# A change to a kernel

A Trainium2 kernel in Tile for eight cores. Each change is traced through the code before it is run; then its result is given, and at the end why.

## The inputs

From the reference program:

~~~python
D_MODEL = 1024
BATCH = 1
SEQ = 256
DEPTH = 1
DEC_BATCH = 1
DEC_SEQ = 512
PAST_LEN = 128
HEAD_DIM = 64
N_Q_HEADS = 8
N_KV_HEADS = 2
GQA_GROUP = N_Q_HEADS // N_KV_HEADS
ATTN_WIDTH = N_Q_HEADS * HEAD_DIM
KV_WIDTH = N_KV_HEADS * HEAD_DIM
WINDOW = 128
BLOCK = 128
ROPE_DIM = HEAD_DIM // 4
ROPE_THETA = 500000.0
HYENA_WIDTH = D_MODEL // 2
HYENA_ORDER = 2
SHORT_CONV = 3
FILTER_EMB = 33
FILTER_HIDDEN = 64
N_DIRS = 2
FILTER_OUT = N_DIRS * HYENA_ORDER * HYENA_WIDTH
DECAY_PCT_SHORT = 0.3
DECAY_PCT_LONG = 1.5
DECAY_TARGET = 1e-2
DECAY_SHIFT = 0.05
D_FF = 4 * D_MODEL
NORM_EPS = 1e-6
Q_END = ATTN_WIDTH
K_END = Q_END + KV_WIDTH
V_END = K_END + KV_WIDTH
HY_END = V_END + (HYENA_ORDER + 1) * HYENA_WIDTH
IN_PROJ_WIDTH = HY_END + 2 * D_MODEL
NEG_INF = -1e30
kernel_name = 'hybrid_swa_hyena_adaln_encoder'
~~~

The reference program's inputs, by name, type and shape, before any split over the cores:

~~~text
x_prompt: bfloat16 [1, 256, 1024]
x_sample: bfloat16 [1, 512, 1024]
c_prompt: bfloat16 [1, 1024]
c_sample: bfloat16 [1, 1024]
w_ada: bfloat16 [1, 1024, 6144]
b_ada: bfloat16 [1, 6144]
norm1_g: bfloat16 [1, 1024]
w_in: bfloat16 [1, 1024, 4352]
attn_sink: bfloat16 [1, 8]
conv_w: bfloat16 [1, 3, 1536]
conv_b: bfloat16 [1, 1536]
filt_w1: bfloat16 [1, 33, 64]
filt_b1: bfloat16 [1, 64]
filt_freq1: bfloat16 [1, 64]
filt_w2: bfloat16 [1, 64, 64]
filt_b2: bfloat16 [1, 64]
filt_freq2: bfloat16 [1, 64]
filt_w3: bfloat16 [1, 64, 2048]
hyena_bias: bfloat16 [1, 2, 512]
w_attn_o: bfloat16 [1, 512, 1024]
w_hyena_o: bfloat16 [1, 512, 1024]
w_out: bfloat16 [1, 1024, 1024]
norm2_g: bfloat16 [1, 1024]
w_up: bfloat16 [1, 1024, 4096]
w_down: bfloat16 [1, 4096, 1024]
w_ada_final: bfloat16 [1024, 2048]
b_ada_final: bfloat16 [2048]
final_g: bfloat16 [1024]
~~~

## The kernel

This version passes the check below. Parts that the changes do not touch are left out, as marked.

~~~python
import math
from contextlib import ExitStack
import numpy as np
import ml_dtypes
from concourse import mybir, bass
from concourse.libnrt import PhysicalAddress, get_dma_mask_from_physical, logical_to_physical_core_id
FP = mybir.dt.float32
BF = mybir.dt.bfloat16
ACT = mybir.ActivationFunctionType
ALU = mybir.AluOpType
AX = mybir.AxisListType
ALLC = ("core_a", "core_b", "hbm")
G = [list(range(8))]
EPS = 1e-6
def bc(ap, dim, n):
    shp = list(ap.shape)
    shp[dim] = n
    return ap.broadcast_to(shp)
def input_shard_spec():
    return {
        "c_sample": (None, ALLC),
        "c_prompt": (None, ALLC),
        "w_ada": (None, ALLC, None),
        "w_ada_final": (ALLC, None),
        "w_up": (None, None, ALLC),
        "w_down": (None, ALLC, None),
    }
# ... lines 28 to 34 left out
    def part(a):
        return np.ascontiguousarray(a.reshape(4, 128, -1).transpose(1, 0, 2))
    fwd = np.stack([part(c[perm]), part(s[perm])], axis=1)
    inv = np.stack([part(c.T), part(s.T)], axis=1)
    def zfeat(L):
        tt = np.linspace(0.0, 1.0, L, dtype=np.float32)[:, None]
        w = (2.0 * math.pi * np.arange(L, dtype=np.float32)[:, None] / L).astype(np.float32)
        fr = np.linspace(1e-4, 15, 16, dtype=np.float32)[None, :]
        return np.concatenate([tt, np.cos(fr * w), -np.sin(fr * w)], axis=-1), tt
# ... lines 44 to 58 left out
    ident = np.eye(128, dtype=np.float32)
    qi = np.arange(128)[:, None]
    kj = np.arange(128)[None, :]
    mprev = np.where(kj >= qi, 0.0, -1e30)
    mnext = np.where(kj <= qi, 0.0, -1e30)
# ... lines 64 to 70 left out
def kernel(tc, ins, outs):
    nc = tc.nc
    T = _tables()
# ... lines 74 to 79 left out
    V, A, P, PE, S = nc.vector, nc.scalar, nc.gpsimd, nc.tensor, nc.sync
    SEQ = ((0, 0, 512), (1, 512, 256))
    def after(inst, other):
        tc.add_manual_dep(inst.ins, other.ins.name, mybir.DependencyInfo(mybir.DependencyClass.Sync, mybir.DependencyReason.DATA))
    ET = mybir.EngineType
    with ExitStack() as top, ExitStack() as stack:
# ... lines 86 to 91 left out
        pa_ = stack.enter_context(tc.psum_pool(name="pat", bufs=3))
        def st(shape, dt, name):
            return sb.tile(shape, dt, name=name)
        def s1(shape, dt, name):
            return pool1.tile(shape, dt, name=name)
        cT = st([128, 2], BF, "cT")
        wada = pool1.tile([128, 2048], BF, name="wada", tag="wa")
        xw = pool1.tile([128, 6, 1024], BF, name="xw", tag="xw")
        xin = [xw[:, i] for i in range(6)]
        misc = st([128, 512], BF, "misc")
        ident, mprev, mnext, swap = (misc[:, 128 * i:128 * i + 128] for i in range(4))
# ... lines 103 to 117 left out
        wG = s1([128, 8, 256], BF, "wG")
# ... lines 119 to 123 left out
        def xload(i, E):
            src = ins["x_sample"][0][128 * i:128 * i + 128] if i < 4 else ins["x_prompt"][0][128 * (i - 4):128 * (i - 3)]
            return E.dma_start(out=xin[i], in_=src)
# ... lines 127 to 139 left out
        P.dma_start(out=vrow[0:48, :], in_=ins["b_ada"].rearrange("o (g p) -> (o g) p", p=128))
        P.dma_start(out=vrow[48:56, :], in_=ins["norm1_g"].rearrange("o (g p) -> (o g) p", p=128))
# ... lines 142 to 144 left out
        HY = 768
# ... lines 146 to 187 left out
        warm = st([128, 1], FP, "warm")
        A.activation(warm[:], epst[:], ACT.Silu)
        m1a = st([128, 8, 32], FP, "m1a")
        m2a = s1([128, 8, 96], FP, "m2a")
        GT = st([128, 8, 2, 96], BF, "GT")
        AH = st([128, 8, 96], BF, "AH")
        cc = stack.enter_context(tc.collective(replica_groups=G, shared_outs=[m1a[:], m2a[:], GT[:], AH[:]], sems=5))
        sems = list(cc.sems)
        def send(cc, sem, dst, src, **kw):
            inc = cc.remote_dma_broadcast_einops(dst, src, remote_sem=sem, **kw)
            cc.wait_inc(sem, inc, acquire=[dst])
        AG = dict(repeat="R p f -> S p R f")
        A2A = dict(rearrange="R p S c -> S p R c")
        cs = st([128, 2], BF, "cs")
        def mods_send(w, n, al, sem, E):
            ps = pt.tile([128, n, 2], FP, name="mp", tag="t")
            for j in range(n):
                PE.matmul(ps[:, j], w[:, 128 * j:128 * j + 128], cs[:], start=True, stop=True)
            mine = st([128, 2 * n], FP, al.name + "m")
            cp = (V.tensor_copy if E is V else A.copy)(mine[:], ps[:].rearrange("p n c -> p (n c)"))
            send(cc, sem, al[:], mine[:], **AG)
            return cp
        def mods_sum(n, al):
            res = st([128, n, 2], FP, al.name + "s")
            V.tensor_reduce(res[:].rearrange("p n c -> p (n c)"), al[:].rearrange("p r f -> p f r"), AX.X, ALU.add)
            return res
        def bc2(ap):
            return bc(ap.unsqueeze(2), 2, 2)
# ... lines 216 to 219 left out
        def square(i, E, sl=slice(0, 1024), acc=None):
            sqj = wk.tile([128, 1024], BF, name="sqj", tag="sqj", bufs=2)
            acc = ssq[i] if acc is None else acc
            if E is V:
                V.scalar_tensor_tensor(sqj[:, sl], xin[i][:, sl], 1.0, xin[i][:, sl], ALU.mult, ALU.mult, accum_out=acc[:])
            else:
                A.activation(sqj[:, sl], xin[i][:, sl], ACT.Square, accum_out=acc[:])
        def scale_a(i):
            V.tensor_scalar(ssq[i][:], ssq[i][:], 1.0 / 1024, EPS, ALU.mult, ALU.add)
            P.tensor_tensor(rs1[i][:], ssq[i][:], mhalf[:], ALU.pow)
        def scale_b(i):
            V.tensor_scalar(xin[i], xin[i], rs1[i][:], None, ALU.mult)
        def flip(i):
            for k in range(8):
                o = xp[k // 2][:, k % 2, 128 * i:128 * i + 128] if i < 4 else xp[4 + k // 4][:, k % 4, 128 * (i - 4):128 * (i - 3)]
                PE.transpose(o, xin[i][:, 128 * k:128 * k + 128], ident)
        h = s1([128, 8, 768], BF, "h")
        def modulate(sq, k, E):
            t0, n = SEQ[sq][1:]
            src = xp[k // 2][:, k % 2, :] if sq == 0 else xp[4 + k // 4][:, k % 4, :]
            if E is V:
                V.tensor_scalar(h[:, k, t0:t0 + n], src, a1[:, k, sq:sq + 1], m1[:, k, sq:sq + 1], ALU.mult, ALU.add)
            else:
                A.activation(h[:, k, t0:t0 + n], src, ACT.Identity, scale=a1[:, k, sq:sq + 1], bias=m1[:, k, sq:sq + 1])
        MAGIC = 12582912.0
        HV = (slice(0, 384), slice(384, 768))
        fu = s1([64, 768], FP, "fu")
        fr = s1([64, 768], FP, "fr")
        def fpre(pairs):
            res = []
            for sl in HV:
                ps = pa_.tile([64, 384], FP, name="fp", tag="a")
                for i, (lhs, rhs) in enumerate(pairs):
                    PE.matmul(ps[:], lhs, rhs[:, sl], start=(i == 0), stop=(i == len(pairs) - 1))
                res.append(ps)
            return res
        def farg(ps, bi):
            for sl, p in zip(HV, ps):
                A.activation(fu[:, sl], p[:], ACT.Identity, scale=fs[:, bi + 1:bi + 2], bias=fb[:, bi:bi + 1])
        def fred(hv=HV, E=V):
            for sl in hv:
                E.tensor_scalar(fr[:, sl], fu[:, sl], MAGIC, MAGIC, ALU.add, ALU.subtract)
                E.tensor_tensor(fu[:, sl], fu[:, sl], fr[:, sl], ALU.subtract)
        def fsin(o, hv=HV):
            for sl in hv:
                A.activation(o[:, sl], fu[:, sl], ACT.Sin, scale=2 * math.pi * (1 - 2e-7))
        def proj(w, sq, order=range(8), late=False):
            t0, n = SEQ[sq][1:]
            ps = (pa_ if late else pt).tile([128, 512], FP, name="pj", tag="a" if late else "t")
            for i, k in enumerate(order):
                PE.matmul(ps[:, 0:n], w[:, k], h[:, k, t0:t0 + n], start=(i == 0), stop=(i == 7))
            return ps[:, 0:n]
        A.activation(cs[:], cT[:], ACT.Silu)
        square(0, A)
# ... lines 274 to 277 left out
        hot = pt.tile([128, 512], FP, name="hot", tag="t")
        for b in range(4):
            xp[b] = (px if b < 3 else pa_).tile([128, 2, 512], BF, name="xpa", tag="x" if b < 3 else "a")
        for _ in range(6):
            PE.matmul(hot[:], ident, misc[:], start=True, stop=True)
        scale_b(0)
        scale_a(2)
        scale_b(1)
        cp = mods_send(wada, 16, m1a, sems[0], V)
        after(gated, cp)
        flip(0)
        flip(1)
# ... lines 290 to 300 left out
        V.tensor_tensor(ssq[3][:], ssq[3][:], ssqh[:], ALU.add)
        scale_a(3)
        farg(f1, 0)
        vp = pt.tile([128, 56], BF, name="vp", tag="t")
        PE.transpose(vp[:], vrow[0:56, :], ident[0:56, 0:56])
        vec = st([128, 88], FP, "vec")
        scale_b(3)
        V.tensor_copy(vec[:, 0:56], vp[:])
        flip(3)
        h1 = s1([64, 768], FP, "fh1")
        fred(HV[:1], P)
        m1 = mods_sum(16, m1a)
        V.tensor_tensor(m1[:], m1[:], bc2(vec[:, 0:16]), ALU.add)
        a1 = st([128, 8, 2], FP, "a1")
        V.scalar_tensor_tensor(a1[:], m1[:, 8:16], 1.0, bc2(vec[:, 48:56]), ALU.add, ALU.mult)
        h1h = s1([64, 768], BF, "h1h")
        h1l = s1([64, 768], BF, "h1l")
        KO = (2, 0, 3, 1, 4, 5, 6, 7)
        for k in KO:
            modulate(0, k, A if k in (0, 1, 6) else V)
        pA0 = proj(wA, 0, KO)
        cvp = pa_.tile([128, 8], BF, name="cvp", tag="a")
        PE.transpose(cvp[0:64, 0:4], cvr[:, 0, :], ident[0:4, 0:4])
        PE.transpose(cvp[64:128, 0:4], cvr[:, 2, :], ident[0:4, 0:4])
        PE.transpose(cvp[:, 4:8], cvr[:, 0:2, :].rearrange("t g c -> t (g c)"), ident[0:4, 0:4])
        pC0 = proj(wC, 0)
        square(5, A)
        fred(HV[1:], V)
# ... lines 329 to 347 left out
        for b in range(2):
            xp[4 + b] = px.tile([128, 4, 256], BF, name="xpb", tag="x")
# ... lines 350 to 352 left out
        for i in range(3):
            V.tensor_scalar(dg[:, i], ident, cv[:, i:i + 1], None, ALU.mult)
        fred()
        h2f = s1([64, 768], BF, "fh2")
        KP = (0, 4, 1, 5, 2, 6, 3, 7)
        for k in KP:
            modulate(1, k, V if k > 3 else A)
        fsin(h2f)
        pB0 = proj(wB, 0)
        uB = s1([128, 768], BF, "uB")
        A.copy(uB[:, 0:512], pB0)
        A.activation(warm[0:64], h2f[:, 0:1], ACT.Exp)
        ah = st([128, 8, 96], BF, "ah")
        cC = s1([128, 770], BF, "cC")
        pr = slice(64, 128)
        def conv_c(a, n):
            d = cC[pr, a:a + n]
            A.activation(d, uC[pr, a + 1:a + 1 + n], ACT.Identity, scale=cv[pr, 5:6], bias=cv[pr, 7:8])
            V.scalar_tensor_tensor(d, uC[pr, a:a + n], cv[pr, 4:5], d, ALU.mult, ALU.add)
            V.scalar_tensor_tensor(d, uC[pr, a + 2:a + 2 + n], cv[pr, 6:7], d, ALU.mult, ALU.add)
        taps = pool1.tile([128, 6, 256], BF, name="taps", tag="wa")
        def tap(j2):
            ps = pa_.tile([128, 2, 256], FP, name="tp", tag="a")
            for jj in range(2):
                j = 2 * j2 + jj
                PE.matmul(ps[:, jj], h2f[:, 128 * j:128 * j + 128], w3pm[:].rearrange("h a b -> h (a b)"), start=True, stop=True)
            V.tensor_tensor(taps[:, 2 * j2:2 * j2 + 2].rearrange("p j (g c) -> p j g c", c=64),
                            ps[:].rearrange("p j (g c) -> p j g c", c=64),
                            bc(dec[:, 2 * j2:2 * j2 + 2].unsqueeze(2), 2, 4), ALU.mult)
        xv = s1([128, 6, 128], BF, "xv")
        def conv_mm(js):
            xvp = px.tile([128, 4, 128], FP, name="xvp", tag="x")
            a, b_ = js[0], js[-1] + 1
            for j in js:
                for i in range(3):
                    b = 256 * (j % 2) + j // 2 + i if j < 4 else 514 + 128 * (j - 4) + i
                    src = uA[:, b:b + 256 - j // 2:2] if j < 4 else uA[:, b:b + 128]
                    PE.matmul(xvp[:, j - a], src, dg[:, i], start=(i == 0), stop=(i == 2))
            V.tensor_tensor(xv[:, a:b_].rearrange("p j (g c) -> p j g c", g=2), xvp[:, 0:b_ - a].rearrange("p j (g c) -> p j g c", g=2),
                            bc(cbr[:, 0:3:2, :].unsqueeze(1), 1, b_ - a), ALU.add)
        hb = [wk.tile([128, 128], FP, name="hb", tag="hb") for _ in range(2)]
# ... lines 394 to 409 left out
        O = [st([96, 7, 512], BF, f"O{i}") for i in range(2)]
        for o in O:
            P.memset(o[:], 0.0)
        wad2 = pool1.tile([128, 6144], BF, name="wad2", tag="xw")
        S.dma_start(out=wad2[:, 0:2048], in_=ins["w_ada"][0][:, 2048:4096])
        S.dma_start(out=wad2[:, 2048:4096], in_=ins["w_ada"][0][:, 4096:6144])
        S.dma_start(out=wad2[:, 4096:6144], in_=ins["w_ada_final"][:, :])
        S.dma_start(out=wo[0:64], in_=ins["w_attn_o"][0].rearrange("(r p) n -> p r n", p=64))
        S.dma_start(out=wo[64:128], in_=ins["w_hyena_o"][0].rearrange("(r p) n -> p r n", p=64))
        S.dma_start(out=x96[0:64, :], in_=ins["x_sample"][0][bass.ds(pid * 64, 64), :])
        S.dma_start(out=x96[64:96, :], in_=ins["x_prompt"][0][bass.ds(pid * 32, 32), :])
        wout_l = []
        for i in range(2):
            wout_l.append(S.dma_start(out=wout[:, 4 * i:4 * i + 4], in_=ins["w_out"][0][512 * i:512 * i + 512].rearrange("(k p) n -> p k n", p=128)))
        spec = s1([128, 2, 6, 128], BF, "spec")
        def spectra(s0, nj, nk, j0, k0, N):
            for cs_ in (1, 0):
                ps = px.tile([128, 512], FP, name="sp", tag="x")
                for kc in range(nk):
                    for j in range(nj):
                        PE.matmul(ps[:, 128 * kc:128 * kc + 128], fwdT[:, cs_, j, 128 * kc:128 * kc + 128],
                                  taps[:, j0 + j, 128 * cs_:128 * cs_ + 128], start=(j == 0), stop=(j == nj - 1))
                src = ps[:, 0:128 * nk].rearrange("p (k c) -> p k c", c=128)
                if cs_:
                    A.activation(spec[:, 1, k0:k0 + nk], src, ACT.Copy, scale=2.0 / N)
                else:
                    V.scalar_tensor_tensor(spec[:, 0, k0:k0 + nk], src, 2.0 / N, bc(hb[s0][:].unsqueeze(1), 1, nk), ALU.mult, ALU.add)
        def forward(rhs):
            U = []
            for c_ in range(2):
                u = px.tile([128, 6, 64], FP, name="U", tag="x")
                for kc in range(6):
                    nj, j0, kk = (4, 0, kc) if kc < 4 else (2, 4, kc - 4)
                    for j in range(nj):
                        PE.matmul(u[:, kc], fwdT[:, c_, j, 128 * kk:128 * kk + 128], rhs(j0 + j),
                                  start=(j == 0), stop=(j == nj - 1))
                U.append(u)
            return U
        def multiply(U, o):
            t1 = wk.tile([128, 2, 6, 64], BF, name="t1", tag="t1")
            t2 = wk.tile([128, 2, 6, 64], BF, name="t2", tag="t2")
            Y = wk.tile([128, 2, 6, 64], BF, name="Y", tag="Y")
            for c_ in range(2):
                V.tensor_tensor(t1[:, c_], U[c_][:], spec[:, 0, :, 64 * o:64 * o + 64], ALU.mult)
                V.tensor_tensor(t2[:, c_], U[c_][:], spec[:, 1, :, 64 * o:64 * o + 64], ALU.mult)
            V.tensor_tensor(Y[:, 0], t1[:, 0], t2[:, 1], ALU.subtract)
            V.tensor_tensor(Y[:, 1], t1[:, 1], t2[:, 0], ALU.add)
            return Y
        qT = s1([64, 768], BF, "qT")
        kT = s1([64, 768], BF, "kT")
        swt = s1([128, 768], BF, "swt")
        def swap_mm(sq):
            t0, n = SEQ[sq][1:]
            sw = pt.tile([128, 512], FP, name="sw", tag="t")
            PE.matmul(sw[:, 0:n], swap, uB[:, t0:t0 + n], start=True, stop=True)
            return sw[:, 0:n]
        def rotate(sq, sw):
            t0, n = SEQ[sq][1:]
            sl = slice(t0, t0 + n)
            V.tensor_tensor(swt[:, sl], sw, rope[:, 1, sl], ALU.mult)
            V.tensor_tensor(uB[:, sl], uB[:, sl], rope[:, 0, sl], ALU.mult)
            V.tensor_tensor(qT[:, sl], uB[0:64, sl], swt[0:64, sl], ALU.add)
            V.tensor_tensor(kT[:, sl], uB[64:128, sl], swt[64:128, sl], ALU.add)
        att = {}
        def blocks_of(i):
            lo, hi = (0, 4) if i < 4 else (4, 6)
            return [b for b in (i - 1, i, i + 1) if lo <= b < hi]
        def att_a(i):
            bl = blocks_of(i)
            w = 128 * len(bl)
            sc = pa_.tile([128, 512], FP, name="sc", tag="a")
            for bi, b in enumerate(bl):
                o = sc[:, 128 * bi:128 * bi + 128]
                PE.matmul(o, qT[:, 128 * i:128 * i + 128], kT[:, 128 * b:128 * b + 128], start=True, stop=(b == i))
                if b != i:
                    PE.matmul(o, ident, mprev if b < i else mnext, start=False, stop=True)
            mx = wk.tile([128, 1], FP, name="mx", tag="mx", bufs=4)
            V.tensor_reduce(mx[:], sc[:, 0:w], AX.X, ALU.max)
            nm = wk.tile([128, 1], FP, name="nm", tag="nm", bufs=4)
            V.tensor_scalar(nm[:], mx[:], -0.125, nsink[:], ALU.mult, ALU.min)
            e = wk.tile([128, 384], BF, name="e", tag="e", bufs=4)
            esum = wk.tile([128, 1], FP, name="esum", tag="esum", bufs=4)
            A.activation(e[:, 0:w], sc[:, 0:w], ACT.Exp, bias=nm[:], scale=0.125, accum_out=esum[:])
            es = wk.tile([128, 1], FP, name="es", tag="es", bufs=4)
            A.activation(es[:], nm[:], ACT.Exp, bias=sink_f[:])
            att[i] = (sc, e, es, esum, bl, w)
        def att_b(i):
            sc, e, es, esum, bl, w = att[i]
            V.tensor_tensor(es[:], es[:], esum[:], ALU.add)
            V.reciprocal(es[:], es[:])
            V.tensor_scalar(e[:, 0:w], e[:, 0:w], es[:], None, ALU.mult)
        def att_c(i):
            sc, e, es, esum, bl, w = att[i]
            ep = sc[:].bitcast(BF)[:, 0:384]
            for bi in range(len(bl)):
                PE.transpose(ep[:, 128 * bi:128 * bi + 128], e[:, 128 * bi:128 * bi + 128], ident)
            eT = wk.tile([128, 384], BF, name="eT", tag="eT", bufs=4)
            A.copy(eT[:, 0:w], ep[:, 0:w])
            att[i] += (eT,)
        def att_d(i):
            sc, e, es, esum, bl, w, eT = att[i]
            oc = sc[0:64, 384:512]
            for bi, b in enumerate(bl):
                PE.matmul(oc, vT[:, b], eT[:, 128 * bi:128 * bi + 128], start=(bi == 0), stop=(bi == len(bl) - 1))
            if i < 4:
                A.copy(ah[0:64, 2 * i:2 * i + 2, 0:64], oc.rearrange("p (s c) -> p s c", c=64))
            else:
                A.copy(ah[0:64, 4 * (i - 4):4 * (i - 3), 64:96], oc.rearrange("p (s c) -> p s c", c=32))
        gt = [wk.tile([128, 8, 96], BF, name="g", tag="g") for _ in range(2)]
        def gate(q, sq):
            ps = proj(wG[:, :, 128 * q:128 * q + 128], sq, late=q == 1)
            CSq = (slice(0, 64), slice(64, 96))[sq]
            A.activation(gt[q][:, :, CSq], ps.rearrange("p (s c) -> p s c", s=8), ACT.Tanh, scale=0.5)
        def gate_send(q):
            ts = V.tensor_scalar(gt[q][:], gt[q][:], 0.5, 0.5, ALU.mult, ALU.add)
            send(cc, sems[3 + q], GT[:, :, q], gt[q][:], **A2A)
            return ts
        vT = s1([128, 6, 64], BF, "vT")
        def flip_v(js):
            vtp = pt.tile([128, 4, 64], BF, name="vtp", tag="t")
            for i, j in enumerate(js):
                b = 1 + 128 * j if j < 4 else 515 + 128 * (j - 4)
                PE.transpose(vtp[:, i], uC[0:64, b:b + 128], ident[0:64, 0:64])
            A.copy(vT[:, js[0]:js[-1] + 1], vtp[:, 0:len(js)])
        sw0 = swap_mm(0)
        rotate(0, sw0)
# ... lines 536 to 542 left out
        spectra(1, 2, 2, 4, 4, 512)
        vp2 = pt.tile([128, 32], BF, name="vp2", tag="t")
        PE.transpose(vp2[:], vrow2[:], ident[0:32, 0:32])
        U0 = forward(lambda j: xv[:, j, 64:128])
        Y0 = multiply(U0, 0)
        V.tensor_copy(vec[:, 56:88], vp2[:])
        att_a(0)
        att_a(1)
        att_a(2)
        yp = px.tile([128, 6, 64], FP, name="yp", tag="x")
        for j in range(6):
            cols = slice(256 * (j % 2) + (j // 2 if j < 4 else 0), 256 * (j % 2) + 256, 2)
            ks = [(c_, kc) for kc in range(4 if j < 4 else 2) for c_ in range(2)]
            for i, (c_, kc) in enumerate(ks):
                PE.matmul(yp[:, j], invT[:, c_, kc, cols], Y0[:, c_, kc if j < 4 else kc + 4], start=(i == 0), stop=(i == len(ks) - 1))
        z1 = s1([128, 6, 64], BF, "z1")
        V.tensor_tensor(z1[:], yp[:], xv[:, :, 0:64], ALU.mult)
        gate(0, 1)
        att_b(0)
        att_b(1)
        att_b(2)
        U1 = forward(lambda j: z1[:, j])
        Y1 = multiply(U1, 1)
        att_c(0)
        att_c(1)
        att_c(2)
        att_d(0)
        att_d(1)
        att_d(2)
        att_a(3)
        att_a(4)
        att_a(5)
        cp2 = mods_send(wad2, 48, m2a, sems[1], A)
        after(wout_l[1], cp2)
        zp = [px.tile([128, 512], FP, name="zp", tag="x") for _ in range(2)]
        for i in range(8):
            PE.matmul(zp[0][64:128, :], Y1[:, i % 2, i // 2], invT[:, i % 2, i // 2, :], start=(i == 0), stop=(i == 7))
        for i in range(4):
            PE.matmul(zp[1][64:128, 0:256], Y1[:, i % 2, 4 + i // 2], invT[:, i % 2, i // 2, 0:512:2], start=(i == 0), stop=(i == 3))
        att_b(3)
# ... lines 583 to 586 left out
        att_c(5)
        V.tensor_tensor(ah[64:128, :, 0:64], zp[0][64:128, :].rearrange("p (s c) -> p s c", c=64),
                        cC[64:128, 0:512].rearrange("p (s c) -> p s c", c=64), ALU.mult)
        V.tensor_tensor(ah[64:128, :, 64:96], zp[1][64:128, 0:256].rearrange("p (s c) -> p s c", c=32),
                        cC[64:128, 514:770].rearrange("p (s c) -> p s c", c=32), ALU.mult)
        gate(0, 0)
        att_d(3)
        att_d(4)
        att_d(5)
        send(cc, sems[2], AH[:], ah[:], **A2A)
        gate_send(0)
        xrp = pa_.tile([128, 8, 96], BF, name="xrp", tag="a")
        for k in range(8):
            PE.transpose(xrp[:, k], x96[:, 128 * k:128 * k + 128], ident[0:96, 0:96])
        gate(1, 0)
        m2 = mods_sum(48, m2a)
        V.tensor_tensor(m2[:, 0:32], m2[:, 0:32], bc2(vec[:, 16:48]), ALU.add)
        V.tensor_tensor(m2[:, 32:48], m2[:, 32:48], bc2(vec[:, 72:88]), ALU.add)
        for o, gcol in ((16, 56), (40, 64)):
            V.tensor_scalar(m2[:, o:o + 8], m2[:, o:o + 8], 1.0, None, ALU.add)
            V.tensor_tensor(m2[:, o:o + 8], m2[:, o:o + 8], bc2(vec[:, gcol:gcol + 8]), ALU.mult)
        m2b = st([128, 48, 2], BF, "m2b")
        V.tensor_copy(m2b[:], m2[:])
        mga = st([128, 8, 2], FP, "mga")
        V.tensor_tensor(mga[:], m2[:, 0:8], m2[:, 16:24], ALU.mult)
        mk = st([2, 4], FP, "mk")
        V.tensor_scalar(mk[:, 0:2], ident[0:2, 0:2], 1.0 / 1024, None, ALU.mult)
        V.tensor_scalar(mk[:, 2:4], ident[0:2, 0:2], EPS, None, ALU.mult)
        def table(src, name):
            t = st([128, 8, 96], FP, name)
            A.copy(t[:, :, 0:64], bc(src[:, :, 0:1], 2, 64))
            A.copy(t[:, :, 64:96], bc(src[:, :, 1:2], 2, 32))
            return t
        xT = st([128, 8, 96], FP, "xT")
        V.tensor_copy(xT[:], xrp[:])
        tA2 = table(m2[:, 16:24], "tA2")
        gate(1, 1)
        gl = gate_send(1)
        A.activation(warm[0:64], gt[1][0:64, 0, 95:96], ACT.Sqrt)
        tGA = table(mga, "tGA")
        XA = st([128, 8, 96], FP, "XA")
        V.tensor_tensor(XA[:], xT[:], tA2[:], ALU.mult)
        brow = st([2, 512], BF, "brow")
        shrow = st([2, 1024], BF, "shrow")
        bcol = st([128, 4, 2], BF, "bcol")
        stack.close()
        pool3 = stack.enter_context(tc.sbuf_pool(name="ph3", bufs=1, reuse_waits="tile"))
        p4 = stack.enter_context(tc.psum_pool(name="p4", bufs=4))
        p2 = stack.enter_context(tc.psum_pool(name="p2", bufs=2))
        pq = stack.enter_context(tc.psum_pool(name="pq", bufs=2))
        def s3(shape, dt, name):
            return pool3.tile(shape, dt, name=name)
        wup = s3([128, 8, 512], BF, "wup")
        wup_l = S.dma_start(out=wup[:], in_=ins["w_up"][0].rearrange("(k p) n -> p k n", p=128))
        after(wup_l, gl)
        wdn = s3([128, 4, 1024], BF, "wdn")
        wdn_l = S.dma_start(out=wdn[:], in_=ins["w_down"][0].rearrange("(k p) n -> p k n", p=128))
        H2 = [s3([128, 8, n, 96], BF, f"H2{i}") for i, n in enumerate((1, 1, 2, 2, 2))]
        HK = ((0, 0), (1, 0), (2, 0), (2, 1), (3, 0), (3, 1), (4, 0), (4, 1))
        stdA = s3([2, 8, 96], BF, "stdA")
        Ds = [s3([128, 8, 2, 64], BF, f"Ds{i}") for i in range(4)]
        Dp = [s3([128, 8, 4, 32], BF, f"Dp{i}") for i in range(2)]
        shared = H2 + [stdA] + Ds + Dp + O
        cc = stack.enter_context(tc.collective(replica_groups=G, shared_outs=[t[:] for t in shared], sems=16))
        sems = list(cc.sems)
        def rows(dst, cols):
            rp = pq.tile([2, 512], FP, name="rp", tag="q")
            for m in range(4):
                PE.matmul(rp[:, 128 * m:128 * m + 128], cols(m), ident, start=True, stop=True)
            A.copy(dst, rp[:])
        GTv = GT[:].rearrange("p r q c -> p (r q) c")
        mgb = []
        for hf in range(2):
            pa = p4.tile([128, 4, 96], FP, name="pa", tag="s")
            ph = p4.tile([128, 4, 96], FP, name="ph", tag="s")
            for mm in range(4):
                m = 4 * hf + mm
                for r in range(8):
                    for ps, p0 in ((pa, 0), (ph, 64)):
                        PE.matmul(ps[:, mm], wo[p0:p0 + 64, r, 128 * m:128 * m + 128], AH[p0:p0 + 64, r], start=(r == 0), stop=(r == 7))
            mg = s3([128, 4, 96], BF, f"mg{hf}")
            mg2 = s3([128, 4, 96], BF, f"mh{hf}")
            mb = s3([128, 4, 96], BF, f"mb{hf}")
            V.tensor_tensor(mg[:], pa[:], GTv[:, 4 * hf:4 * hf + 4], ALU.mult)
            V.tensor_tensor(mg2[:], ph[:], GTv[:, 8 + 4 * hf:12 + 4 * hf], ALU.mult)
            V.tensor_tensor(mb[:], mg[:], mg2[:], ALU.add)
            mgb.append(mb)
        tG1 = table(m2[:, 0:8], "tG1")
        tG2 = table(m2[:, 24:32], "tG2")
        tAF = table(m2[:, 40:48], "tAF")
        for hf in range(2):
            rows(shrow[:, 512 * hf:512 * hf + 512], lambda m: m2b[:, 32 + 4 * hf + m])
        po = [p2.tile([128, 2, 96], FP, name="po", tag="p") for _ in range(2)]
        po += [p4.tile([128, 2, 96], FP, name="po", tag="s") for _ in range(2)]
        for m in range(8):
            for k in range(4):
                PE.matmul(po[m // 2][:, m % 2], wout[:, k, 128 * m:128 * m + 128], mgb[0][:, k], start=(k == 0 and m % 2 == 0), stop=False)
        x2 = s3([128, 8, 96], FP, "x2")
        pos = s3([128, 8, 96], FP, "pos")
        for c in range(4):
            for m in (2 * c, 2 * c + 1):
                for k in range(4, 8):
                    PE.matmul(po[c][:, m % 2], wout[:, k, 128 * m:128 * m + 128], mgb[1][:, k - 4], start=False, stop=(k == 7 and m % 2 == 1))
            sl = slice(2 * c, 2 * c + 2)
            ga = wk.tile([128, 2, 96], FP, name="ga", tag="ga")
            V.tensor_tensor(ga[:], po[c][:], tGA[:, sl], ALU.mult)
            A.copy(pos[:, sl], po[c][:])
            xa = s3([128, 2, 96], BF, f"xa{c}")
            if c == 0:
                for i in range(2):
                    V.tensor_tensor(xa[:, i], ga[:, i], XA[:, i], ALU.add)
                    send(cc, sems[i], H2[i][:, :, 0], xa[:, i], **AG)
            else:
                last = V.tensor_tensor(xa[:], ga[:], XA[:, sl], ALU.add)
                send(cc, sems[c + 1], H2[c + 1][:].rearrange("p r k c -> p r (k c)"), xa[:].rearrange("p k c -> p (k c)"), **AG)
        bps = pq.tile([128, 4, 2], FP, name="bps", tag="q")
        for m in range(4):
            for k in range(8):
                PE.matmul(bps[:, m], wup[:, k, 128 * m:128 * m + 128], m2b[:, 8 + k], start=(k == 0), stop=(k == 7))
        V.tensor_copy(bcol[:], bps[:])
        after(wdn_l, last)
        sq2 = s3([128, 8, 96], BF, "sq2")
        for sl in (slice(0, 4), slice(4, 8)):
            V.tensor_tensor(x2[:, sl], pos[:, sl], tG1[:, sl], ALU.mult)
            V.tensor_tensor(x2[:, sl], x2[:, sl], xT[:, sl], ALU.add)
            A.activation(sq2[:, sl], x2[:, sl], ACT.Square)
        us = [p4.tile([128, 512], FP, name="us", tag="s") for _ in range(4)]
        up = [p2.tile([128, 2, 256], FP, name="upp", tag="p") for _ in range(2)]
        def up_mm(k, m, sq):
            h_, o = HK[k]
            w = wup[:, k, 128 * m:128 * m + 128]
            if sq == 0:
                PE.matmul(us[m][:], w, H2[h_][:, :, o, 0:64], start=(k == 0), stop=False)
            else:
                PE.matmul(up[m // 2][:, m % 2], w, H2[h_][:, :, o, 64:96], start=(k == 0 and m % 2 == 0), stop=False)
        def up_step(k):
            for m in range(4):
                for sq in range(2):
                    up_mm(k, m, sq)
        for k in range(2):
            up_step(k)
        ss = pq.tile([128, 96], FP, name="ss", tag="q")
        for k in range(8):
            PE.matmul(ss[:], ones[:], sq2[:, k], start=(k == 0), stop=(k == 7))
        CS = (slice(0, 64), slice(64, 96))
        std = s3([2, 96], BF, "std")
        for sq in range(2):
            A.activation(std[:, CS[sq]], ss[0:2, CS[sq]], ACT.Sqrt, scale=mk[:, sq:sq + 1], bias=mk[:, 2 + sq:3 + sq])
        send(cc, sems[5], stdA[:], std[:], **AG)
        r2 = s3([128, 96], FP, "r2")
        V.tensor_scalar(r2[:], ss[:], 1.0 / 1024, EPS, ALU.mult, ALU.add)
        V.reciprocal(r2[:], r2[:])
        V.tensor_tensor(tG2[:], tG2[:], bc(r2[:].unsqueeze(1), 1, 8), ALU.mult)
        for k in range(2, 4):
            up_step(k)
        rows(brow[:], lambda m: bcol[:, m])
        for k in range(4, 7):
            up_step(k)
        act = s3([128, 4, 768], BF, "act")
        ra = [s3([128, 512], BF, f"ra{m}") for m in range(6)]
        for m in range(4):
            up_mm(7, m, 0)
            PE.matmul(us[m][:], brow[:, 128 * m:128 * m + 128], stdA[:, :, CS[0]], start=False, stop=True)
            A.activation(ra[m][:], us[m][:], ACT.Relu)
            V.tensor_tensor(act[:, m, 0:512], ra[m][:], ra[m][:], ALU.mult)
        for m in range(4):
            up_mm(7, m, 1)
        for j in range(2):
            for m in (2 * j, 2 * j + 1):
                PE.matmul(up[j][:, m % 2], brow[:, 128 * m:128 * m + 128], stdA[:, :, CS[1]], start=False, stop=(m % 2 == 1))
            A.activation(ra[4 + j][:].rearrange("p (a c) -> p a c", a=2), up[j][:], ACT.Relu)
            r_ = ra[4 + j][:].rearrange("p (a c) -> p a c", a=2)
            V.tensor_tensor(act[:, 2 * j:2 * j + 2, 512:768], r_, r_, ALU.mult)
        x3 = s3([128, 8, 96], FP, "x3")
        xf = s3([128, 8, 96], BF, "xf")
        NT = (64, 32)
        def down(sq, c, D, sem, nm):
            t0, n, nt = SEQ[sq][1], SEQ[sq][2], NT[sq]
            dm = pool3.tile([128, 8, nm, nt], BF, name=f"dm{sq}{c}", tag="dm", bufs=4)
            for mm in range(nm):
                m = nm * c + mm
                if sq == 0:
                    ps = p4.tile([128, 512], FP, name="dn", tag="s")
                else:
                    ps = p2.tile([128, 256], FP, name="dnp", tag="p")
                for k in (0, 1, 2, 3):
                    PE.matmul(ps[:], wdn[:, k, 128 * m:128 * m + 128], act[:, k, t0:t0 + n], start=(k == 0), stop=(k == 3))
                A.copy(dm[:, :, mm], ps[:].rearrange("p (s c) -> p s c", c=nt))
            send(cc, sem, D[:].rearrange("p r m c -> p r (m c)"), dm[:].rearrange("p s m c -> p s (m c)"), **A2A)
        sq3 = {}
        def total(sq, c, D, nm):
            nt, cs_ = NT[sq], CS[sq]
            sl = slice(nm * c, nm * c + nm)
            s = s3([128, nm, nt], FP, f"s{sq}{c}")
            if sq == 0:
                V.tensor_reduce(s[:], D[:].rearrange("p r m c -> p m c r"), AX.X, ALU.add)
                src = s[:]
            else:
                sp = p2.tile([128, nm, nt], FP, name="sp", tag="p")
                for r in range(8):
                    PE.matmul(sp[:], ident, D[:, r], start=(r == 0), stop=(r == 7))
                src = sp[:]
            V.tensor_tensor(s[:], src, tG2[:, sl, cs_], ALU.mult)
            V.tensor_tensor(x3[:, sl, cs_], s[:], x2[:, sl, cs_], ALU.add)
            q = s3([128, nm, nt], BF, f"q{sq}{c}")
            V.tensor_tensor(q[:], x3[:, sl, cs_], x3[:, sl, cs_], ALU.mult)
            (V if (sq, c) == (1, 1) else P).tensor_tensor(xf[:, sl, cs_], x3[:, sl, cs_], tAF[:, sl, cs_], ALU.mult)
            for mm in range(nm):
                sq3[sq, nm * c + mm] = q[:, mm]
        def sums(sq, ms):
            for m in ms:
                PE.matmul(fss[sq], sq3[sq, m], ones[:, 0:1], start=(m == 0), stop=(m == 7))
                PE.matmul(fst[sq], ones[:, 0:NT[sq]], sq3[sq, m], start=(m == 0), stop=(m == 7))
        yo = s3([96, 1024], BF, "yo")
        r3 = s3([96, 1], FP, "r3")
        def to_first(sem, dst, src):
            for arm in tc.SwitchCoreId([ET.Pool], n=256):
                rank = arm.logical % 8
                phys = [logical_to_physical_core_id(arm.logical - rank + r, arm.node_id_4) for r in range(8)]
                masks = [get_dma_mask_from_physical(p, phys[0]) for p in phys]
                pa = PhysicalAddress.from_phys(phys[0])
                for i in range(2):
                    cols = slice(512 * i, 512 * i + 512)
                    if rank:
                        cc.remote_dma(dst[i][:, rank - 1], src[:, cols], remote_sem=sem[i], pid=pa.pnc, routing_id=pa.rid, dma_engine_mask=masks[rank])
                    else:
                        cc.wait_inc(sem[i], sum(bin(m).count("1") for m in masks[1:]), acquire=[dst[i]])
        yts = {}
        def turn(sq, ms):
            pr, cs_ = CS[sq], CS[sq]
            for m in ms:
                if m % 4 == 0:
                    yts[sq, m // 4] = p4.tile([96, 512], FP, name="yt", tag="s")
                yt = yts[sq, m // 4]
                PE.matmul(yt[pr, 128 * (m % 4):128 * (m % 4) + 128], xf[:, m, cs_], ident, start=(m % 4 == 0), stop=False)
        srs = {}
        def roots(sq):
            nt, pr = NT[sq], CS[sq]
            srs[sq] = s3([2, nt], BF, f"sr{sq}")
            A.activation(r3[pr], fss[sq], ACT.Sqrt, scale=1.0 / 1024, bias=epst[pr])
            A.activation(srs[sq][:], fst[sq][0:2], ACT.Sqrt, scale=mk[:, sq:sq + 1], bias=mk[:, 2 + sq:3 + sq])
            V.reciprocal(r3[pr], r3[pr])
        def finish(sq, sem, out):
            nt, cs_ = NT[sq], CS[sq]
            pr = CS[sq]
            sr = srs[sq]
            for hf in range(2):
                PE.matmul(yts[sq, hf][pr], sr[:], shrow[:, 512 * hf:512 * hf + 512], start=False, stop=True)
            A.activation(yo[pr, 0:512], yts[sq, 0][pr], ACT.Copy, scale=r3[pr])
            V.tensor_scalar(yo[pr, 512:1024], yts[sq, 1][pr], r3[pr], None, ALU.mult)
            ov = out[0].rearrange("(r j) n -> j r n", j=nt)
            S.dma_start(out=out[0][0:nt], in_=yo[pr])
            to_first(sem, [O[i][pr] for i in range(2)], yo[pr])
            for i in range(2):
                S.dma_start(out=ov[:, 1:8, 512 * i:512 * i + 512], in_=O[i][pr])
        fs_ = [pq.tile([128, 512], FP, name="fss", tag="q") for _ in range(2)]
        fss = [fs_[0][0:64, 0:1], fs_[1][64:96, 0:1]]
        fst = [fs_[1][0:64, 64:128], None]
        fst[1] = None
        for c in range(4):
            down(0, c, Ds[c], sems[6 + c], 2)
        total(0, 0, Ds[0], 2)
        down(1, 0, Dp[0], sems[10], 4)
        total(0, 1, Ds[1], 2)
        down(1, 1, Dp[1], sems[11], 4)
        sums(0, range(4))
        turn(0, range(4))
        total(0, 2, Ds[2], 2)
        sums(0, range(4, 6))
        turn(0, range(4, 6))
        total(0, 3, Ds[3], 2)
        total(1, 0, Dp[0], 4)
        sums(0, range(6, 8))
        turn(0, range(6, 8))
        fst[1] = p2.tile([32, 512], FP, name="fst1", tag="p")[:, 0:32]
        roots(0)
        sums(1, range(4))
        turn(1, range(4))
        total(1, 1, Dp[1], 4)
        finish(0, sems[12:14], outs[1])
        sums(1, range(4, 8))
        roots(1)
        turn(1, range(4, 8))
        finish(1, sems[14:16], outs[0])
~~~

## The check

Each version is built for the chip and then run in the instruction-level simulator with its race detector on. The run must end, and the outputs must be finite and agree with the reference within bounds. A version can fail by a data race, a semaphore race, a deadlock, NaN or inf, wrong values, a read of memory that it has not written, or a refusal by the build. The simulator fills memory that was never written with NaN and refuses most reads of bytes that still belong to an earlier tile. Tile gives a tile its slot at its first write; tiles of one tag take their slots in the order in which the code first writes them, while other ready work may be reordered; a deadlock over slots is found when the kernel is built.

## Change 1, to the kernel above

~~~diff
--- before.py
+++ after.py
@@ -304,12 +304,12 @@
         vp = pt.tile([128, 56], BF, name="vp", tag="t")
         PE.transpose(vp[:], vrow[0:56, :], ident[0:56, 0:56])
         vec = st([128, 88], FP, "vec")
+        m1 = mods_sum(16, m1a)
         scale_b(3)
         V.tensor_copy(vec[:, 0:56], vp[:])
         flip(3)
         h1 = s1([64, 768], FP, "fh1")
         fred(HV[:1], P)
-        m1 = mods_sum(16, m1a)
         V.tensor_tensor(m1[:], m1[:], bc2(vec[:, 0:16]), ALU.add)
         a1 = st([128, 8, 2], FP, "a1")
         V.scalar_tensor_tensor(a1[:], m1[:, 8:16], 1.0, bc2(vec[:, 48:56]), ALU.add, ALU.mult)
@@ -474,15 +474,22 @@
         def blocks_of(i):
             lo, hi = (0, 4) if i < 4 else (4, 6)
             return [b for b in (i - 1, i, i + 1) if lo <= b < hi]
+        def att_m(i):
+            bl = blocks_of(i)
+            sc = pa_.tile([128, 512], FP, name="sc", tag="a")
+            first = True
+            for bi, b in enumerate(bl):
+                if b != i:
+                    PE.matmul(sc[:, 128 * bi:128 * bi + 128], ident, mprev if b < i else mnext, start=first, stop=False)
+                    first = False
+            att[i] = sc
         def att_a(i):
             bl = blocks_of(i)
             w = 128 * len(bl)
-            sc = pa_.tile([128, 512], FP, name="sc", tag="a")
+            sc = att[i]
             for bi, b in enumerate(bl):
-                o = sc[:, 128 * bi:128 * bi + 128]
-                PE.matmul(o, qT[:, 128 * i:128 * i + 128], kT[:, 128 * b:128 * b + 128], start=True, stop=(b == i))
-                if b != i:
-                    PE.matmul(o, ident, mprev if b < i else mnext, start=False, stop=True)
+                PE.matmul(sc[:, 128 * bi:128 * bi + 128], qT[:, 128 * i:128 * i + 128], kT[:, 128 * b:128 * b + 128],
+                          start=False, stop=(bi == len(bl) - 1))
             mx = wk.tile([128, 1], FP, name="mx", tag="mx", bufs=4)
             V.tensor_reduce(mx[:], sc[:, 0:w], AX.X, ALU.max)
             nm = wk.tile([128, 1], FP, name="nm", tag="nm", bufs=4)
@@ -517,7 +524,7 @@
                 A.copy(ah[0:64, 4 * (i - 4):4 * (i - 3), 64:96], oc.rearrange("p (s c) -> p s c", c=32))
         gt = [wk.tile([128, 8, 96], BF, name="g", tag="g") for _ in range(2)]
         def gate(q, sq):
-            ps = proj(wG[:, :, 128 * q:128 * q + 128], sq, late=q == 1)
+            ps = proj(wG[:, :, 128 * q:128 * q + 128], sq, late=(q, sq) == (1, 0))
             CSq = (slice(0, 64), slice(64, 96))[sq]
             A.activation(gt[q][:, :, CSq], ps.rearrange("p (s c) -> p s c", s=8), ACT.Tanh, scale=0.5)
         def gate_send(q):
@@ -546,9 +553,10 @@
         U0 = forward(lambda j: xv[:, j, 64:128])
         Y0 = multiply(U0, 0)
         V.tensor_copy(vec[:, 56:88], vp2[:])
-        att_a(0)
-        att_a(1)
-        att_a(2)
+        for i in range(3):
+            att_m(i)
+        for i in range(3):
+            att_a(i)
         yp = px.tile([128, 6, 64], FP, name="yp", tag="x")
         for j in range(6):
             cols = slice(256 * (j % 2) + (j // 2 if j < 4 else 0), 256 * (j % 2) + 256, 2)
@@ -569,11 +577,10 @@
         att_d(0)
         att_d(1)
         att_d(2)
-        att_a(3)
-        att_a(4)
-        att_a(5)
-        cp2 = mods_send(wad2, 48, m2a, sems[1], A)
-        after(wout_l[1], cp2)
+        for i in range(3, 6):
+            att_m(i)
+        for i in range(3, 6):
+            att_a(i)
         zp = [px.tile([128, 512], FP, name="zp", tag="x") for _ in range(2)]
         for i in range(8):
             PE.matmul(zp[0][64:128, :], Y1[:, i % 2, i // 2], invT[:, i % 2, i // 2, :], start=(i == 0), stop=(i == 7))
@@ -590,15 +597,21 @@
         V.tensor_tensor(ah[64:128, :, 64:96], zp[1][64:128, 0:256].rearrange("p (s c) -> p s c", c=32),
                         cC[64:128, 514:770].rearrange("p (s c) -> p s c", c=32), ALU.mult)
         gate(0, 0)
+        gate(1, 1)
         att_d(3)
         att_d(4)
         att_d(5)
         send(cc, sems[2], AH[:], ah[:], **A2A)
         gate_send(0)
+        cp2 = mods_send(wad2, 48, m2a, sems[1], A)
         xrp = pa_.tile([128, 8, 96], BF, name="xrp", tag="a")
         for k in range(8):
             PE.transpose(xrp[:, k], x96[:, 128 * k:128 * k + 128], ident[0:96, 0:96])
+        xT = st([128, 8, 96], FP, "xT")
         gate(1, 0)
+        V.tensor_copy(xT[:], xrp[:])
+        gl = gate_send(1)
+        A.activation(warm[0:64], gt[1][0:64, 0, 95:96], ACT.Sqrt)
         m2 = mods_sum(48, m2a)
         V.tensor_tensor(m2[:, 0:32], m2[:, 0:32], bc2(vec[:, 16:48]), ALU.add)
         V.tensor_tensor(m2[:, 32:48], m2[:, 32:48], bc2(vec[:, 72:88]), ALU.add)
@@ -617,15 +630,8 @@
             A.copy(t[:, :, 0:64], bc(src[:, :, 0:1], 2, 64))
             A.copy(t[:, :, 64:96], bc(src[:, :, 1:2], 2, 32))
             return t
-        xT = st([128, 8, 96], FP, "xT")
-        V.tensor_copy(xT[:], xrp[:])
         tA2 = table(m2[:, 16:24], "tA2")
-        gate(1, 1)
-        gl = gate_send(1)
-        A.activation(warm[0:64], gt[1][0:64, 0, 95:96], ACT.Sqrt)
         tGA = table(mga, "tGA")
-        XA = st([128, 8, 96], FP, "XA")
-        V.tensor_tensor(XA[:], xT[:], tA2[:], ALU.mult)
         brow = st([2, 512], BF, "brow")
         shrow = st([2, 1024], BF, "shrow")
         bcol = st([128, 4, 2], BF, "bcol")
@@ -671,11 +677,9 @@
             V.tensor_tensor(mg2[:], ph[:], GTv[:, 8 + 4 * hf:12 + 4 * hf], ALU.mult)
             V.tensor_tensor(mb[:], mg[:], mg2[:], ALU.add)
             mgb.append(mb)
+        XA = st([128, 8, 96], FP, "XA")
+        V.tensor_tensor(XA[:], xT[:], tA2[:], ALU.mult)
         tG1 = table(m2[:, 0:8], "tG1")
-        tG2 = table(m2[:, 24:32], "tG2")
-        tAF = table(m2[:, 40:48], "tAF")
-        for hf in range(2):
-            rows(shrow[:, 512 * hf:512 * hf + 512], lambda m: m2b[:, 32 + 4 * hf + m])
         po = [p2.tile([128, 2, 96], FP, name="po", tag="p") for _ in range(2)]
         po += [p4.tile([128, 2, 96], FP, name="po", tag="s") for _ in range(2)]
         for m in range(8):
@@ -699,6 +703,8 @@
             else:
                 last = V.tensor_tensor(xa[:], ga[:], XA[:, sl], ALU.add)
                 send(cc, sems[c + 1], H2[c + 1][:].rearrange("p r k c -> p r (k c)"), xa[:].rearrange("p k c -> p (k c)"), **AG)
+        for hf in range(2):
+            rows(shrow[:, 512 * hf:512 * hf + 512], lambda m: m2b[:, 32 + 4 * hf + m])
         bps = pq.tile([128, 4, 2], FP, name="bps", tag="q")
         for m in range(4):
             for k in range(8):
@@ -710,15 +716,17 @@
             V.tensor_tensor(x2[:, sl], pos[:, sl], tG1[:, sl], ALU.mult)
             V.tensor_tensor(x2[:, sl], x2[:, sl], xT[:, sl], ALU.add)
             A.activation(sq2[:, sl], x2[:, sl], ACT.Square)
+        tG2 = table(m2[:, 24:32], "tG2")
+        tAF = table(m2[:, 40:48], "tAF")
         us = [p4.tile([128, 512], FP, name="us", tag="s") for _ in range(4)]
         up = [p2.tile([128, 2, 256], FP, name="upp", tag="p") for _ in range(2)]
-        def up_mm(k, m, sq):
+        def up_mm(k, m, sq, stop=False):
             h_, o = HK[k]
             w = wup[:, k, 128 * m:128 * m + 128]
             if sq == 0:
-                PE.matmul(us[m][:], w, H2[h_][:, :, o, 0:64], start=(k == 0), stop=False)
+                PE.matmul(us[m][:], w, H2[h_][:, :, o, 0:64], start=(k == 0), stop=stop)
             else:
-                PE.matmul(up[m // 2][:, m % 2], w, H2[h_][:, :, o, 64:96], start=(k == 0 and m % 2 == 0), stop=False)
+                PE.matmul(up[m // 2][:, m % 2], w, H2[h_][:, :, o, 64:96], start=(k == 0 and m % 2 == 0), stop=stop)
         def up_step(k):
             for m in range(4):
                 for sq in range(2):
@@ -740,20 +748,22 @@
         for k in range(2, 4):
             up_step(k)
         rows(brow[:], lambda m: bcol[:, m])
-        for k in range(4, 7):
+        for k in range(4, 6):
             up_step(k)
+        for sq in range(2):
+            for m in range(4):
+                o = us[m][:] if sq == 0 else up[m // 2][:, m % 2]
+                PE.matmul(o, brow[:, 128 * m:128 * m + 128], stdA[:, :, CS[sq]], start=False, stop=False)
+        up_step(6)
         act = s3([128, 4, 768], BF, "act")
         ra = [s3([128, 512], BF, f"ra{m}") for m in range(6)]
         for m in range(4):
-            up_mm(7, m, 0)
-            PE.matmul(us[m][:], brow[:, 128 * m:128 * m + 128], stdA[:, :, CS[0]], start=False, stop=True)
+            up_mm(7, m, 0, True)
             A.activation(ra[m][:], us[m][:], ACT.Relu)
             V.tensor_tensor(act[:, m, 0:512], ra[m][:], ra[m][:], ALU.mult)
         for m in range(4):
-            up_mm(7, m, 1)
+            up_mm(7, m, 1, m % 2 == 1)
         for j in range(2):
-            for m in (2 * j, 2 * j + 1):
-                PE.matmul(up[j][:, m % 2], brow[:, 128 * m:128 * m + 128], stdA[:, :, CS[1]], start=False, stop=(m % 2 == 1))
             A.activation(ra[4 + j][:].rearrange("p (a c) -> p a c", a=2), up[j][:], ACT.Relu)
             r_ = ra[4 + j][:].rearrange("p (a c) -> p a c", a=2)
             V.tensor_tensor(act[:, 2 * j:2 * j + 2, 512:768], r_, r_, ALU.mult)
@@ -790,7 +800,7 @@
             V.tensor_tensor(x3[:, sl, cs_], s[:], x2[:, sl, cs_], ALU.add)
             q = s3([128, nm, nt], BF, f"q{sq}{c}")
             V.tensor_tensor(q[:], x3[:, sl, cs_], x3[:, sl, cs_], ALU.mult)
-            (V if (sq, c) == (1, 1) else P).tensor_tensor(xf[:, sl, cs_], x3[:, sl, cs_], tAF[:, sl, cs_], ALU.mult)
+            (P if (sq, c) in ((0, 0), (0, 1), (0, 2)) else V).tensor_tensor(xf[:, sl, cs_], x3[:, sl, cs_], tAF[:, sl, cs_], ALU.mult)
             for mm in range(nm):
                 sq3[sq, nm * c + mm] = q[:, mm]
         def sums(sq, ms):
@@ -849,22 +859,18 @@
         down(1, 0, Dp[0], sems[10], 4)
         total(0, 1, Ds[1], 2)
         down(1, 1, Dp[1], sems[11], 4)
-        sums(0, range(4))
+        total(0, 2, Ds[2], 2)
+        sums(0, range(6))
         turn(0, range(4))
-        total(0, 2, Ds[2], 2)
-        sums(0, range(4, 6))
-        turn(0, range(4, 6))
         total(0, 3, Ds[3], 2)
+        sums(0, range(6, 8))
+        turn(0, range(4, 8))
+        roots(0)
+        finish(0, sems[12:14], outs[1])
+        fst[1] = p2.tile([32, 512], FP, name="fst1", tag="p")[:, 0:32]
         total(1, 0, Dp[0], 4)
-        sums(0, range(6, 8))
-        turn(0, range(6, 8))
-        fst[1] = p2.tile([32, 512], FP, name="fst1", tag="p")[:, 0:32]
-        roots(0)
-        sums(1, range(4))
-        turn(1, range(4))
         total(1, 1, Dp[1], 4)
-        finish(0, sems[12:14], outs[1])
-        sums(1, range(4, 8))
+        sums(1, range(8))
         roots(1)
-        turn(1, range(4, 8))
+        turn(1, range(8))
         finish(1, sems[14:16], outs[0])
~~~

### Trace

1. The hunks, in order.
 (a) `m1 = mods_sum(16, m1a)` moves ahead of `scale_b(3)` on VectorE; it touches m1a.
 (b) New `att_m` writes masks into the pat tile `sc`, tag "a". `att_a` adds scores with `start=False`.
 (c) `gate`: only (1,0) stays on tag "a"; (1,1) goes to pt, tag "t".
 (d) `att_m`/`att_a` loops replace the single calls. The wad2 `mods_send` leaves its place, and `after(wout_l[1], cp2)` goes.
 (e) `gate(1, 1)` precedes `att_d(3)`. `mods_send(wad2…)` follows `gate_send(0)`. xT, `gate_send(1)` and the Sqrt warm-up come before m2.
 (f) XA is made after `stack.close()`. tG2, tAF and the shrow rows come later.
 (g) `up_mm` gains `stop`; the brow matmuls come before k=6.
 (h) xf uses Pool only for (0,0..2).
 (i) The tail is reordered: `finish(0)` precedes total(1,*), and fst[1] is made later.

2. Hunk (a). Could VectorE wait on an arrival that needs its own later work? m1a is filled by `send(cc, sems[0], …)`, whose source `mine` comes from `V.tensor_copy` issued before `flip(0)`. Every core does that before its reduce. `scale_b(3)` and `V.tensor_copy(vec[:, 0:56], vp[:])` only run later, and `bc2(vec[:, 0:16])` still follows the vec copy. No cycle.

3. Hunk (b), i=0: bl=[0,1]. `att_m` skips b=0 and writes mnext at columns 128:256 with start=True. The Trainium skill's PSUM page says that such a matmul clears the bits of the whole 2 KiB bank over the quadrants written, here all four. The score at 0:128 has start=False, finds clear bits and overwrites. The score at 128:256 finds set bits and adds. Right.

4. i=1: bl=[0,1,2]. mprev at 0:128 has start=True, mnext at 256:384 has start=False on clear bits and overwrites. Scores then add, overwrite, add. i=3: bl=[2,3], so the start is on b=2. i=4: bl=[4,5], mask at 128:256. i=5: bl=[4,5], mask at 0:128. Every i has at least one neighbour, so each bank gets exactly one clearing matmul before the scores. -1e30 plus a score rounds to -1e30 either way round, so softmax is unchanged.

5. Could the scheduler put the unmasked score ahead of the clearing matmul, as their columns differ? The clear touches bits and not data, and that block takes a single matmul, so its value would survive. For i=1 the second mask could be hurt if it ran before the first, but both become ready with the same slot, are issued in code order on one queue, and MATMULs complete in program order. `po` and `up` already depend on this idiom. Columns 0:128 for i=0 never see a stop; `up` with m even never did either, and stop has no effect on the data.

6. Slots of tag "a", three of them: sc0, sc1, sc2 are first written in `att_m(0..2)`; sc3..5 come after att_d(0..2), whose `A.copy(ah…)` is the last reader. Then xrp takes sc3's slot after att_d(3), and gate(1,0) takes sc4's. No tile waits on a later tile. `att[i] = sc` is replaced by the tuple in `att_a` before `att_b` unpacks it.

7. Hunks (c) and (e): tag "t" sees gate(0,0), gate(1,1), mp. Each is drained by one ScalarE instruction that follows its matmuls, so the bank frees whatever the buffer count. The mp tile is 48·2·4 = 384 bytes, within a bank.

8. gt[1] is now first written before `gate_send(0)`. Does tag "g" hold two slots? The line `gt = [wk.tile(…, tag="g") for _ in range(2)]` takes wk's default count, which is in left-out lines. With one slot, ScalarE's gate(1,1) would wait for the release of gt[0] after `gate_send(0)`, while the AH send ahead of it needs att_d(3..5) copies behind gate(1,1) on ScalarE: a possible cycle. The paired allocation of g and hb suggests two slots, but no printed line settles it. It stays as a residual risk, not a finding.

9. Removed wait: `after(wout_l[1], cp2)` delayed the second wout load. No printed line makes cp2 a producer or reader of wout, and Tile tracks accesses to that tile by itself. The send order becomes AH, GT0, m2a, GT1, on sems[2], [3], [1], [4]. Each semaphore serves one transfer, so no increment can stand in for another. m2a is read only by `mods_sum(48, m2a)`, after the send.

10. wup waits on gl, which now precedes `mods_sum(48, m2a)`. Could wup or H2 overwrite m2a or wad2 early? They are pool1 tiles, and the new pool carries `reuse_waits="tile"`; Tile orders reuse from the earlier tile's accessors. The manual edge to gl was in addition to that. The mp matmuls also precede gate(1,0) in the code.

11. xT has its copy before its two readers, XA and x2. The warm-up reads gt[1] after gate(1,1), gate(1,0) and ts, so all columns exist; 0.5·tanh+0.5 is not below zero.

12. Hunk (f): `st` after `stack.close()` was already used for tG1, so the pool is still open. XA is written before ga needs it. tG2 is written before `V.tensor_tensor(tG2[:], …r2…)`, tAF before total. shrow is first read in `finish`. Tag "q" keeps the order rp, rp, bps, ss, rp, fss, fss.

13. Hunk (g): brow matmuls have K=2, rhs stdA[:, :, 0:64] = 8·64 = 512 columns into us[m], and 8·32 = 256 into up. They come after k=0, so the bits are set and they add; k=6 and 7 add afterwards. The sum has the same terms. Does stdA need anything behind it? `std` needs ss, issued after step 1, and its send needs no H2[4]. `up_mm(7, m, 0, True)` ends each us group before Relu; up reads come after all four m.

14. Hunk (i). sums(0, range(6)) needs sq3 for m=0..5: totals c=0,1,2 give those. turn(0, range(4)) opens yts[0,0] at m=0; turn(0, range(4, 8)) opens yts[0,1] at m=4. roots(0) follows m=7. fss[1] lies in quadrant 2 of fs_[1], fst[0] in quadrants 0 and 1, so sums(1)'s clear leaves fst[0] alone.

15. Tag "p", two slots: `fst[1] = p2.tile(…)` is called before total(1,0) but first written in sums(1), so the order is sp, sp, fst1. The first sp is released by `V.tensor_tensor(s[:], src, …)`, then fst1 takes it. No cycle. Tag "s": the four yt tiles follow the dn tiles as before.

16. On rank 0, `cc.wait_inc(sem[i], …)` may hold Pool until peers send. Do peers need later Pool work of rank 0? Their finish(0) needs only Ds, sent by `down(0, c)` earlier. The Dp sends also precede it. Hunk (h) moves xf of (1,0) and (1,1) to VectorE, so nothing afterwards on Pool but the second to_first is held back. sems[12:14] and [14:16] stay apart. xf is SBUF on all sides, legal for VectorE.

17. Weighing. No step reached a certain failure. The riskiest new access is the start=False score onto columns no mask covered; the start=True mask in the same bank closes it. The remaining doubt is wk's slot count for "g", which would show as a deadlock. A pass is forecast.

Verdict before the run: it passes the check (chance of passing: 81 in 100).

### Result

The version passed the check.

## Why change 1 passed

A near version deadlocked:

~~~text
concourse.bass_interp.DeadlockException: Deadlock detected!
Tile pj_947 (needed by I-948, InstMatmult from kernel.py::270) is waiting for a slot of tag 'a' of pool 'pat' (bufs=3); all of that tag's slots are held by sc_861, sc_863, sc_865.
If the tiles on a line above must be live at the same time, raise bufs= for their tag or give some of them another tag.
Core 0, ins I-949, InstMatmult from kernel.py::270 deadlocked waiting for instruction I-948, InstMatmult from kernel.py::270 to start in instruction I-949
Core 0, ins I-950, InstMatmult from kernel.py::270 deadlocked waiting for instruction I-949, InstMatmult from kernel.py::270 to start in instruction I-950
[cut]
~~~

From that version to this one:

~~~diff
--- before.py
+++ after.py
@@ -525,5 +525,5 @@
         gt = [wk.tile([128, 8, 96], BF, name="g", tag="g") for _ in range(2)]
         def gate(q, sq):
-            ps = proj(wG[:, :, 128 * q:128 * q + 128], sq, late=q == 1)
+            ps = proj(wG[:, :, 128 * q:128 * q + 128], sq, late=(q, sq) == (1, 0))
             CSq = (slice(0, 64), slice(64, 96))[sq]
             A.activation(gt[q][:, :, CSq], ps.rearrange("p (s c) -> p s c", s=8), ACT.Tanh, scale=0.5)
~~~

The riskiest point was the PSUM slots of tag "a". `gate(1, 1)` now stands before `att_d(3)`, while the three slots of `pa_` (`bufs=3`) hold the score tiles of i = 3, 4, 5. Each is read until its `A.copy(ah…)` in `att_d`, which comes later in the code.

`late=(q, sq) == (1, 0)` keeps it right: `late` is False for (1, 1), so `proj` takes its tile from `pt`, tag "t". Of the gates only `gate(1, 0)` still uses "a", after `att_d(5)` and xrp.

The near version differs in that line alone. With `late=q == 1`, `gate(1, 1)` asked "a" for a fourth live tile. The message shows it: `pj_947` waits for tag 'a' of 'pat', "held by sc_861, sc_863, sc_865", and matmuls I-949 and I-950 queue behind I-948. That the three are those of i = 3 to 5 is inferred from the code. The `att_d` matmuls, and the `A.copy(ah…)` after each that would free its tile, stand behind the gate's matmuls in the code.

The check states that Tile gives a tile its slot at its first write and that tiles of a tag are first written in code order; the message shows the consequence here, where the engines also keep the written order: a tile whose slot is released only by work that has to stay behind its own writer never gets it. In the earlier kernel `late=q == 1` was harmless because `gate(1, 1)` came after `att_d(5)`.

The trace in hindsight. Steps 6 and 7 decided it: the tag "a" users after the change and `gate(1, 1)` on tag "t". They never say that `gate(1, 1)` on "a" would have locked, and step 17 names the start=False score on unmasked columns as riskiest instead.

Step 16 is false at "may hold Pool until peers send": by default `cc.wait_inc` executes nothing and holds no engine; later accesses of the buffers in `acquire=` wait. "needs only Ds" is also too narrow: `finish(0)` reads `shrow` and, through xf, tAF, both built from m2, hence from the m2a transfer, sent earlier. The step also misreads hunk (h): it moves xf of (0,3) and (1,0) to VectorE, and (1,1) was there already.

Step 5 is false at "its value would survive": a start=False matmul adds to the old data where the bit is still set, so a score ahead of the clear could have added to what an earlier tile left in the bank. Only the order of mask before score protects it. Step 12 is false at "before ga needs it": `ga` is made from `po` and `tGA`, and it is `xa` that reads XA; XA is still written in time.

Step 8 rested on the left-out slot count of wk; the pass settles that no deadlock arises there. Step 9's removed edge and step 10's pool reuse ran clean in the simulator, which proves nothing for the chip.

To carry over. When a block that takes a PSUM tile moves ahead of the last readers of older tiles, count the live tiles of its tag at the new place against `bufs`, and check whether a change of tag in the same diff is what makes the move possible.
